# A change to a kernel

A Trainium2 kernel in Tile for eight cores. Each change is traced through the code before it is run; then its result is given, and at the end why.

## The inputs

From the reference program:

~~~python
D_MODEL = 1024
BATCH = 1
SEQ = 512
DEPTH = 2
GRID_W = 64
CTX_LEN = 256
CONV_WIDTH = 512
CONV_TAPS = 3
HG_WIDTH = 512
HG_HEADS = 4
HG_HEAD_DIM = HG_WIDTH // HG_HEADS
MIX_WIDTH = CONV_WIDTH + HG_WIDTH
PROJ_WIDTH = 3 * CONV_WIDTH + 5 * HG_WIDTH
PROJ_SPLITS = (CONV_WIDTH, 2 * CONV_WIDTH, 3 * CONV_WIDTH, 3 * CONV_WIDTH + HG_WIDTH, 3 * CONV_WIDTH + 2 * HG_WIDTH, 3 * CONV_WIDTH + 3 * HG_WIDTH, 3 * CONV_WIDTH + 4 * HG_WIDTH)
CTX_STATE_LO = 3 * CONV_WIDTH + HG_WIDTH
CTX_STATE_HI = 3 * CONV_WIDTH + 4 * HG_WIDTH
CHUNK = 16
N_GROUPS = 4
EXPERTS_PER_GROUP = 8
N_EXPERTS = N_GROUPS * EXPERTS_PER_GROUP
TOP_K = 2
D_EXPERT = 512
ROUTE_BLOCK = 128
N_MOD = 6
NORM_EPS = 1e-6
kernel_name = 'hybrid_conv_hgrn2_hmoe_dit'
_first_inputs = setup_float32
_narrow_inputs = setup_float32
~~~

The reference program's inputs, by name, type and shape, before any split over the cores:

~~~text
x: bfloat16 [1, 512, 1024]
c: bfloat16 [1, 1024]
ctx: bfloat16 [1, 256, 1024]
c_ctx: bfloat16 [1024]
norm_w: bfloat16 [2, 2, 1024]
w_ada: bfloat16 [2, 1024, 6144]
b_ada: bfloat16 [2, 6144]
w_in: bfloat16 [2, 1024, 4096]
conv_w: bfloat16 [2, 3, 512]
conv_norm_w: bfloat16 [2, 512]
hg_lb: bfloat16 [2, 2, 512]
hg_norm_w: bfloat16 [2, 128]
w_out: bfloat16 [2, 1024, 1024]
w_rg: bfloat16 [2, 1024, 4]
b_rg: bfloat16 [2, 4]
w_re: bfloat16 [2, 1024, 32]
b_re: bfloat16 [2, 32]
w_e_gu: bfloat16 [2, 32, 1024, 1024]
w_e_down: bfloat16 [2, 32, 512, 1024]
final_norm_w: bfloat16 [1024]
~~~

## The kernel

This version passes the check below. Parts that the changes do not touch are left out, as marked.

~~~python
import numpy as np
import ml_dtypes
import concourse.bass as bass
from concourse import mybir
F32 = mybir.dt.float32
BF = mybir.dt.bfloat16
U32 = mybir.dt.uint32
I32 = mybir.dt.int32
ACT = mybir.ActivationFunctionType
ALU = mybir.AluOpType
AX = mybir.AxisListType
DBG = None
NC = 8
GROUP = [list(range(NC))]
EPS = 1e-6
LOG_FLOOR = 2e-9
LEVELS = (64, 32, 16, 8)
NSET = 6
def input_shard_spec():
    A = ("core_a", "core_b", "hbm")
    return {
        "x": (None, A, None),
        "ctx": (None, A, None),
        "w_ada": (None, None, A),
        "b_ada": (None, A),
        "conv_w": (None, None, A),
        "hg_lb": (None, None, A),
        "w_e_gu": (None, A, None, None),
        "w_e_down": (None, A, None, None),
    }
def _const_tables():
# ... lines 32 to 34 left out
    W = np.zeros((n, 2, NSET, n), np.float32)
# ... lines 36 to 46 left out
    wo = np.zeros((n, 2, n), np.float32)
    wo[:, 0] = tau > t
    wo[:, 1] = tau < t
    ident = np.eye(n, dtype=np.float32)
# ... lines 51 to 65 left out
C_W = 0
C_WO = C_W + 2 * NSET * 128
C_SU = C_WO + 256
C_IOTA = C_SU + 128
C_MASK = C_IOTA + 128
C_ONES = C_MASK + 96
C_M128 = C_ONES + 128
C_CM = C_M128 + 128
C_END = C_CM + 128
R_FN = 0
R_HG = 8
R_CN = 10
R_LB = 18
R_CV = 20
R_C, R_CC, R_BA, R_NW = 0, 8, 16, 28
def kernel(tc, ins, outs):
    nc = tc.nc
    pid = nc.partition_id()
    out = outs[0]
    V, S, G, T = nc.vector, nc.scalar, nc.gpsimd, nc.tensor
    def dbg(name, ap):
        if DBG is None:
            return
        sh = list(ap.shape)
        d = nc.dram_tensor("dbg_" + name, sh, ap.dtype)
        DBG.append("dbg_" + name)
        nc.sync.dma_start(out=d.ap() if hasattr(d, "ap") and callable(getattr(d, "ap")) else d[tuple(slice(None) for _ in sh)], in_=ap)
    from contextlib import ExitStack
    with ExitStack() as es:
        ET = mybir.EngineType
# ... lines 96 to 100 left out
        class _Cur:
            def tile(self, *a, **k):
                return self.cur.tile(*a, **k)
# ... lines 104 to 108 left out
        def ps(shape, dt=F32, name="ps"):
            return pp.tile(shape, dt, name=name, tag="ps")
        vca = ipool.tile([60, 128], BF, name="vca")
        vec = cpool.tile([32, 128], BF, name="vec")
        ca = cpool.tile([128, 256], BF, name="ca")
        cb = cpool.tile([128, C_END], BF, name="cb")
        xin = ipool.tile([96, 1024], BF, name="xin")
        ta, tb = _const_tables()
        cadram = nc.inline_tensor(ta, name="catab")
        cdram = nc.inline_tensor(tb, name="ctab")
        wada0 = ipool.tile([128, 8, 768], BF, name="wada0")
# ... lines 120 to 130 left out
        hdram = nc.inline_tensor(np.array([[1.0, 0.0]] * 4 + [[0.0, 1.0]] * 4, np.float32), name="hvtab")
        hv01 = cpool.tile([64, 2], F32, name="hv01")
        ident = ca[:, 0:128]
        ones = cb[:, C_ONES:C_ONES + 128]
        def load_win(l, gate=None):
            w = wpool.tile([128, 8, 640], BF, name="win", tag="win")
            if gate is not None:
                gate(w[:, 0, 128:129])
            src = ins["w_in"][l].rearrange("(kt p) c -> p kt c", p=128)
            for dst, sec in ((128, 4), (192, 5), (0, 3), (64, 3), (384, 0), (448, 7), (512, 1), (576, 2)):
                nc.sync.dma_start(out=w[:, :, dst:dst + 64], in_=src[:, :, bass.ds(pid * 64 + sec * 512, 64)])
            nc.sync.dma_start(out=w[:, :, 256:384], in_=src[:, :, bass.ds((pid // 2) * 128 + 6 * 512, 128)])
            return w
        def load_wout(l, gate=None):
            wr = wpool.tile([128, 4, 1024], BF, name="wor", tag="wor")
            wc = wpool.tile([128, 4, 1024], BF, name="woc", tag="woc")
            if gate is not None:
                gate(wc[:, 0, 0:1])
            nc.sync.dma_start(out=wc[:], in_=ins["w_out"][l, 0:512, :].rearrange("(r p) d -> p r d", p=128))
            nc.sync.dma_start(out=wr[:], in_=ins["w_out"][l, 512:1024, :].rearrange("(h p) d -> p h d", p=128))
            wr36 = wpool.tile([128, 8, 36], BF, name="wr36", tag="wr36")
            nc.sync.dma_start(out=wr36[:, :, 0:4], in_=ins["w_rg"][l].rearrange("(kt p) c -> p kt c", p=128))
            nc.sync.dma_start(out=wr36[:, :, 4:36], in_=ins["w_re"][l].rearrange("(kt p) c -> p kt c", p=128))
            wrf = wpool.tile([128, 8, 36], F32, name="wrf", tag="wrf")
            brf = wpool.tile([128, 36], BF, name="brf", tag="brf")
            nc.sync.dma_start(out=brf[:, 0:4], in_=ins["b_rg"][l:l + 1, :].broadcast_to([128, 4]))
            nc.sync.dma_start(out=brf[:, 4:36], in_=ins["b_re"][l:l + 1, :].broadcast_to([128, 32]))
            return wr, wc, wrf, brf, wr36
        def load_expert(l, e, p, gate=None):
            gu = p.tile([128, 8, 1024], BF, name="gu", tag="gu", bufs=3 if p is epool else 1)
            dn = p.tile([128, 4, 1024], BF, name="dn", tag="dn", bufs=3 if p is epool else 1)
            if gate is not None:
                gate(gu[:, 0, 0:1])
            for h in range(2):
                nc.sync.dma_start(out=gu[:, 4 * h:4 * h + 4, :], in_=ins["w_e_gu"][l, e, 512 * h:512 * h + 512].rearrange("(kt p) c -> p kt c", p=128))
            nc.sync.dma_start(out=dn[:], in_=ins["w_e_down"][l, e].rearrange("(kt p) c -> p kt c", p=128))
            return gu, dn
        win = [load_win(0), None]
        nc.sync.dma_start(out=cb[:], in_=cdram[:, :])
        nc.sync.dma_start(out=hv01[:], in_=hdram[bass.ds(pid, 1), :].broadcast_to([64, 2]))
        nc.sync.dma_start(out=vec[R_FN:R_FN + 8, :], in_=ins["final_norm_w"].rearrange("(a p) -> a p", p=128))
        nc.sync.dma_start(out=vec[R_HG:R_HG + 2, :], in_=ins["hg_norm_w"][:, :])
        nc.sync.dma_start(out=vec[R_CN:R_CN + 8, :], in_=ins["conv_norm_w"].rearrange("l (r p) -> (l r) p", p=128))
        nc.sync.dma_start(out=vec[R_LB:R_LB + 2, :].rearrange("l (d c) -> l d c", d=2), in_=ins["hg_lb"].rearrange("d l c -> l d c"))
        nc.sync.dma_start(out=vec[R_CV:R_CV + 6, 0:64], in_=ins["conv_w"].rearrange("l t c -> (l t) c"))
        vap = ps([128, 60], BF)
        T.transpose(vap[:], vca[:], ca[0:60, 0:60])
        vat = cpool.tile([128, 60], F32, name="vat")
        V.tensor_copy(vat[:], vap[:])
        sc = cpool.tile([128, 8, 2], BF, name="sc")
        S.activation(sc[:], vat[:, R_C:R_C + 16].rearrange("p (v k) -> p k v", v=2), ACT.Silu)
        def ada(l, w):
            mine = cpool.tile([128, 12], F32, name="mine", tag="mine", bufs=2)
            p_ = ps([128, 6, 2])
            for j in range(6):
                for kt in range(8):
                    T.matmul(p_[:, j, :], lhsT=w[:, kt, j * 128:j * 128 + 128], rhs=sc[:, kt, :], start=(kt == 0), stop=(kt == 7))
            V.tensor_tensor(mine[:].rearrange("p (j v) -> p j v", v=2), p_[:], vat[:, R_BA + 6 * l:R_BA + 6 * l + 6].unsqueeze(2).broadcast_to([128, 6, 2]), op=ALU.add)
            return mine
        allm = [cpool.tile([128, 8, 12], F32, name="allm", tag="allm%d" % l) for l in range(2)]
        xT = cpool.tile([128, 8, 96], F32, name="xT")
# ... lines 192 to 195 left out
        epst = cpool.tile([128, 1], F32, name="epst")
        V.memset(epst[:], EPS)
        mine0 = ada(0, wada0)
        with tc.collective(replica_groups=GROUP, shared_outs=[allm[0][:]], sems=1) as cc:
            (recv,) = cc.sems
            inc = cc.remote_dma_broadcast_einops(allm[0][:], mine0[:], remote_sem=recv, repeat="R p f -> S p R f")
            cc.wait_inc(recv, inc, acquire=[allm[0][:]])
        init_es.close()
        def expand(l):
            al = allm[l][:].rearrange("p r (j v) -> p (r j) v", v=2)
            mods = {m: al[:, 8 * m:8 * m + 8, :] for m in (2, 5)}
            for i, (ms, mc) in enumerate(((0, 1), (3, 4))):
                a1 = cpool.tile([128, 8, 2], F32, name="a1", tag="a1_%d" % i, bufs=2)
                nw = vat[:, R_NW + 16 * l + 8 * i:R_NW + 16 * l + 8 * i + 8].unsqueeze(2).broadcast_to([128, 8, 2])
                V.scalar_tensor_tensor(a1[:], al[:, 8 * mc:8 * mc + 8, :], 1.0, nw, op0=ALU.add, op1=ALU.mult)
                mods["A%d" % i] = a1[:]
                mods["B%d" % i] = al[:, 8 * ms:8 * ms + 8, :]
            return mods
        def halves(nt):
            return [(0, 0, 64)] + ([(1, 64, 96)] if nt == 96 else [])
        def mtt(dst, src, mod, nt, op, k0=0, k1=8):
            for v, c0, c1 in halves(nt):
                V.tensor_tensor(dst[:, :, c0:c1], src[:, :, c0:c1], mod[:, k0:k1, v:v + 1].broadcast_to([128, k1 - k0, c1 - c0]), op=op)
        def rstd_of(ssps, dst):
            lnv = pool.tile(list(dst.shape), F32, name="lnv", tag="lnv%d" % dst.shape[-1])
            S.activation(lnv[:], ssps, ACT.Ln, bias=epst[0:dst.shape[0], :])
            S.activation(dst, lnv[:], ACT.Exp, scale=-0.5)
        def norm_stats(nt):
            S.preload_act_table_set("natural_log_exp_and_others")
            sq = pool.tile([128, 8, nt], BF, name="sq", tag="sq")
            S.activation(sq[:], xT[:, :, 0:nt], ACT.Square)
            p_ = ps([128, nt])
            for dt in range(8):
                T.matmul(p_[:], lhsT=ca[:, 128:256], rhs=sq[:, dt, :], start=(dt == 0), stop=(dt == 7))
            r = pool.tile([128, nt], F32, name="rstd", tag="rstd%d" % nt)
            rstd_of(p_[:], r[:])
            return r
        def normmod(mods, i, nt, dst, dstb):
            xn = pool.tile([128, 8, nt], F32, name="xn", tag="xn")
            r = norm_stats(nt)
            mtt(xn[:], xT[:, :, 0:nt], mods["A%d" % i], nt, ALU.mult)
            if i == 0:
                S.preload_act_table_set("silu_and_others")
            V.tensor_tensor(xn[:], xn[:], r[:].unsqueeze(1).broadcast_to([128, 8, nt]), op=ALU.mult)
            if dst is not None:
                mtt(dst, xn[:], mods["B%d" % i], nt, ALU.add)
                S.copy(dstb, dst)
            else:
                mtt(dstb, xn[:], mods["B%d" % i], nt, ALU.add)
        def mixer(l, every, mid):
            last = l == 1
            w = win[l]
            ntk = 64 if last else 96
            groups = ("lat",) if last else ("lat", "ctx")
            send = pool.tile([128, 8, 2, ntk], BF, name="send", tag="send")
            def tok_rhs(g, kt):
                return every[0][:, kt] if g == "lat" else every[1][:, kt]
            def tile_lhs(ti, kt):
                if ti < 4:
                    return every[0][:, kt, 2 * ti:2 * ti + 2, :]
                return every[1][:, kt, 4 * (ti - 4):4 * (ti - 4) + 4, :]
            lgf = pool.tile([128, 6, 128], BF, name="lgf", tag="lgf")
            kt_ = pool.tile([128, 6, 128], BF, name="ktok", tag="ktok")
            vt_ = pool.tile([128, 6, 128], BF, name="vtok", tag="vtok")
            th = pool.tile([128, 6, 128], F32, name="th", tag="th")
# ... lines 261 to 278 left out
            qc = pool.tile([128, 768], BF, name="qc", tag="qc")
            kc = pool.tile([128, 768], BF, name="kc", tag="kc")
            gpos = {"lat": (0, 512), "ctx": (512, 256)}
            for g in groups:
                o, n = gpos[g]
                p_ = ps([128, n])
                for kt in range(8):
                    T.matmul(p_[:], lhsT=w[:, kt, 128:256], rhs=tok_rhs(g, kt), start=(kt == 0), stop=(kt == 7))
                S.activation(kc[:, o:o + n], p_[:], ACT.Tanh, scale=0.5)
                if last:
                    V.tensor_scalar(kc[:, o:o + n], kc[:, o:o + n], lbv[:, 1:2], lbv[:, 2:3], op0=ALU.mult, op1=ALU.add)
                else:
                    V.tensor_scalar(kc[:, o:o + n], kc[:, o:o + n], -0.5, 0.5, op0=ALU.mult, op1=ALU.add)
# ... lines 292 to 294 left out
                sq = pool.tile([128, n], F32, name="sigq", tag="sigq")
                S.activation(sq[:], p_[:], ACT.Tanh, scale=0.5)
                V.scalar_tensor_tensor(qc[:, o:o + n], sq[:], 1.0, p_[:], op0=ALU.add, op1=ALU.mult)
            for g in groups:
                o, n = gpos[g]
                p1 = ps([128, n])
                for kt in range(8):
                    T.matmul(p1[:], lhsT=w[:, kt, 384:512], rhs=tok_rhs(g, kt), start=(kt == 0), stop=(kt == 7))
                p2 = ps([128, n])
                for kt in range(8):
                    T.matmul(p2[:], lhsT=w[:, kt, 512:640], rhs=tok_rhs(g, kt), start=(kt == 0), stop=(kt == 7))
                c0, c1 = (0, 64) if g == "lat" else (64, 96)
                sg = pool.tile([128, n], F32, name="sigg", tag="sigq")
                S.activation(sg[64:128, :], p1[64:128, :], ACT.Tanh, scale=0.5)
                V.scalar_tensor_tensor(send[64:128, :, 0, c0:c1], sg[64:128, :].rearrange("p (r t) -> p r t", r=8), 1.0, p1[64:128, :].rearrange("p (r t) -> p r t", r=8), op0=ALU.add, op1=ALU.mult)
                bgs = pool.tile([64, n], BF, name="bgs", tag="bgs")
                S.activation(bgs[:], p1[0:64, :], ACT.Copy)
                hvs = pool.tile([64, n], F32, name="hvs", tag="hvs")
                S.activation(hvs[:], p2[64:128, :], ACT.Copy)
                pc = ps([64, n])
                if g == "lat":
                    V.tensor_tensor(upl[:, 1:9, 1:65], p2[0:64, :].rearrange("p (r t) -> p r t", r=8), hvs[:].rearrange("p (r t) -> p r t", r=8), op=ALU.mult)
# ... lines 317 to 320 left out
                for i, (ap, di) in enumerate(taps):
                    T.matmul(pc[:], lhsT=dgs[l][:, di, :], rhs=ap, start=(i == 0), stop=(i == len(taps) - 1))
                V.tensor_tensor(send[0:64, :, 0, c0:c1], pc[:].rearrange("p (r t) -> p r t", r=8), bgs[:].rearrange("p (r t) -> p r t", r=8), op=ALU.mult)
            mid()
            big = pool.tile([128, 6144], BF, name="big", tag="big")
            S.preload_act_table_set("natural_log_exp_and_others")
            S.activation(lgf[:], th[:], ACT.Ln, scale=1.0 if last else 0.5)
            E = big[:, 0:3072].rearrange("p (s t c) -> p s t c", t=6, s=4)
            ED = big[:, 3072:4608].rearrange("p (a t c) -> p a t c", a=2, t=6)
            EI = big[:, 4608:5376].rearrange("p (t c) -> p t c", t=6)
            KO = big[:, 5376:6144].rearrange("p (t c) -> p t c", t=6)
            tiles = (0, 1, 2, 3) if last else (0, 1, 2, 3, 4, 5)
            for ti in tiles:
                pl = ps([128, 512])
                pd = ps([128, 256])
# ... lines 336 to 350 left out
            dch = pool.tile([128, 6], F32, name="dch", tag="dch")
            S.activation(dch[:], pt[:], ACT.Exp)
            eo = pool.tile([128, 6, 128], BF, name="eo", tag="eo")
            for d in range(2):
                p_ = ps([128, 6, 64])
                T.matmul(p_[:], lhsT=cb[:, C_WO + d * 128:C_WO + d * 128 + 128], rhs=lgf[:, :, d * 64:d * 64 + 64], start=True, stop=True)
                S.activation(eo[:, :, d * 64:d * 64 + 64], p_[:], ACT.Exp)
            V.tensor_tensor(KO, eo[:], kt_[:], op=ALU.mult)
            Sb = pool.tile([128, 6, 128], BF, name="Sb", tag="Sb")
            if not last:
                G.memset(Sb[0:64, 4, :], 0.0)
                G.memset(Sb[64:128, 5, :], 0.0)
            stp = None
            for i in range(5):
# ... lines 365 to 367 left out
                st = pool.tile([128, 128], F32, name="st", tag="st", bufs=3)
# ... lines 369 to 377 left out
            QD = pool.tile([128, 768], BF, name="QD", tag="QD")
            KD = pool.tile([128, 768], BF, name="KD", tag="KD")
            QI = pool.tile([128, 768], BF, name="QI", tag="QI")
            for g in groups:
# ... lines 382 to 386 left out
                    def half(ap, par):
                        return ap.rearrange("p t (b two h) -> p (t b) two h", two=2, h=H)[:, :, par, :]
# ... lines 389 to 412 left out
                c3 = pool.tile([128, 3, nt, 32], F32, name="c3", tag="c3")
                c1 = pool.tile([128, nt, 32], F32, name="c1", tag="c1")
# ... lines 415 to 419 left out
                P = pool.tile([128, nt, 128], BF, name="P", tag="P")
# ... lines 421 to 433 left out
        def combine(l, rx, wo, mods, nt):
            wr, wc, wrf, brf, wr36 = wo
            V.tensor_copy(wrf[:], wr36[:])
            o = pool.tile([128, 4, nt], F32, name="osum", tag="osum")
            rv = rx[:].rearrange("p (h two) a t -> p h two a t", two=2)
            V.tensor_tensor(o[:], rv[:, :, 0, 1, 0:nt], rv[:, :, 1, 1, 0:nt], op=ALU.add)
            sqo = pool.tile([128, 4, nt], BF, name="sqo", tag="sqo")
            S.activation(sqo[:], o[:], ACT.Square)
            sqc = pool.tile([128, 8, nt], BF, name="sqc", tag="sqc")
            S.activation(sqc[0:64], rx[0:64, :, 0, 0:nt], ACT.Square)
            p_ = ps([128, 4, nt])
            T.matmul(p_[:], lhsT=cb[:, C_M128:C_M128 + 128], rhs=sqo[:], start=True, stop=True)
            p2 = ps([64, nt])
            for r in range(8):
                T.matmul(p2[:], lhsT=cb[0:64, C_CM:C_CM + 64], rhs=sqc[0:64, r, :], start=(r == 0), stop=(r == 7))
            rso = pool.tile([128, 4, nt], F32, name="rso", tag="rso")
            rsc = pool.tile([64, nt], F32, name="rsc", tag="rsc")
            rstd_of(p_[:], rso[:])
            rstd_of(p2[:], rsc[:])
            yr = pool.tile([128, 4, nt], BF, name="yr", tag="yr")
            yc = pool.tile([128, 4, nt], BF, name="yc", tag="yc")
            V.tensor_tensor(o[:], o[:], rso[:], op=ALU.mult)
            V.scalar_tensor_tensor(yr[0:64], o[0:64], vt[0:64, R_HG + l:R_HG + l + 1], rv[64:128, :, 0, 0, 0:nt], op0=ALU.mult, op1=ALU.mult)
            V.scalar_tensor_tensor(yr[64:128], o[64:128], vt[64:128, R_HG + l:R_HG + l + 1], rv[64:128, :, 1, 0, 0:nt], op0=ALU.mult, op1=ALU.mult)
            for b in range(2):
                V.tensor_tensor(yc[64 * b:64 * b + 64], rv[0:64, :, b, 0, 0:nt], rsc[:].unsqueeze(1).broadcast_to([64, 4, nt]), op=ALU.mult)
            for hf in range(2):
                p_ = ps([128, 4, 128])
                for j in range(4):
                    dt = hf * 4 + j
                    for r in range(4):
                        T.matmul(p_[:, j, 0:nt], lhsT=wc[:, r, dt * 128:dt * 128 + 128], rhs=yc[:, r, :], start=(r == 0), stop=False)
                    for h in range(4):
                        T.matmul(p_[:, j, 0:nt], lhsT=wr[:, h, dt * 128:dt * 128 + 128], rhs=yr[:, h, :], start=False, stop=(h == 3))
                tm = pool.tile([128, 4, nt], F32, name="tm", tag="tm", bufs=2)
                mtt(tm[:], p_[:, :, 0:nt], mods[2], nt, ALU.mult, hf * 4, hf * 4 + 4)
                V.tensor_tensor(xT[:, hf * 4:hf * 4 + 4, 0:nt], xT[:, hf * 4:hf * 4 + 4, 0:nt], tm[:], op=ALU.add)
        iota32 = cpool.tile([128, 32], F32, name="iota32")
        Lg = cpool.tile([128, 8], F32, name="Lg")
        V.memset(Lg[:], -3e38)
        def route(l, h2f, wo, nt, hs):
# ... lines 475 to 478 left out
            Le = pool.tile([nt, 32], F32, name="Le", tag="Le")
            V.tensor_tensor(Lg[0:nt, 0:4], p_[:, 0:4], brf[0:nt, 0:4], op=ALU.add)
            V.tensor_tensor(Le[:], p_[:, 4:36], brf[0:nt, 4:36], op=ALU.add)
            g8 = pool.tile([nt, 8], F32, name="g8", tag="g8")
            gi = pool.tile([nt, 8], U32, name="gi", tag="gi")
            V.max(g8[:], Lg[0:nt, :])
            V.max_index(gi[:], g8[:], Lg[0:nt, :])
            sm = pool.tile([nt, 16], F32, name="sm", tag="sm")
            V.tensor_copy(sm[:, 0:1], gi[:, 0:1])
            V.tensor_scalar(sm[:, 1:2], g8[:, 0:1], -1.0, None, op0=ALU.mult)
            eg = pool.tile([nt, 4], F32, name="eg", tag="eg")
            S.activation(eg[:], Lg[0:nt, 0:4], ACT.Exp, bias=sm[:, 1:2], accum_out=sm[:, 2:3])
            V.reciprocal(sm[:, 3:4], sm[:, 2:3])
            oh = pool.tile([nt, 4], F32, name="oh", tag="oh")
            V.tensor_scalar(oh[:], iota32[0:nt, 0:4], sm[:, 0:1], -1e30, op0=ALU.not_equal, op1=ALU.mult)
            Lm = pool.tile([nt, 4, 8], F32, name="Lm", tag="Lm")
            V.tensor_tensor(Lm[:], Le[:].rearrange("p (g e) -> p g e", g=4), oh[:].unsqueeze(2).broadcast_to([nt, 4, 8]), op=ALU.add)
            m8 = pool.tile([nt, 8], F32, name="m8", tag="m8")
            mi = pool.tile([nt, 8], U32, name="mi", tag="mi")
# ... lines 498 to 507 left out
            ga = pool.tile([nt, 32], F32, name="ga", tag="ga")
            gb = pool.tile([nt, 32], F32, name="gb", tag="gb")
# ... lines 510 to 512 left out
        iotap = cpool.tile([128, 1], F32, name="iotap")
        io32 = cb[:, C_IOTA:C_IOTA + 128]
        NS = 3
        def plan(l, gall, nt, mp):
            mg = pool.tile([nt, 8, 4], F32, name="mg", tag="mg")
            V.tensor_copy(mg[:], gall[:, :, bass.ds(pid * 4, 4)])
            sel = pool.tile([nt, 8, 4], BF, name="sel", tag="sel")
# ... lines 520 to 527 left out
            ci = pool.tile([128, 4], I32, name="ci", tag="ci")
            V.tensor_scalar(ci[:], pcn[:], 127.0, None, op0=ALU.add)
            V.tensor_scalar(ci[:], ci[:], 7, None, op0=ALU.arith_shift_right)
            xe = pool.tile([128, 4], F32, name="xe", tag="xe")
            V.tensor_scalar(xe[:], ci[:], -1.0, 0.0, op0=ALU.add, op1=ALU.max)
            bend = pool.tile([128, 5], F32, name="bend", tag="bend")
# ... lines 534 to 536 left out
            em = pool.tile([128, 3, 16], F32, name="em", tag="em")
            for e in range(3):
                V.tensor_scalar(em[:, e, :], io32[:, 0:16], bend[:, e + 1:e + 2], None, op0=ALU.is_ge)
            ireg = mp.tile([128, 32], I32, name="ireg", tag="ireg")
            bf = pool.tile([128, 16], F32, name="bf", tag="bf")
# ... lines 542 to 550 left out
            nm = pool.tile([128, 4], F32, name="nm", tag="nm")
# ... lines 552 to 556 left out
            pos = pool.tile([nt, 8, 4], F32, name="pos", tag="pos")
            V.tensor_copy(pos[:], pz[:])
            pd = pool.tile([nt, 8, 4], I32, name="pd", tag="pd")
            V.tensor_copy(pd[:], pz[:])
            V.tensor_scalar(pd[:], pd[:], 7, None, op0=ALU.arith_shift_right)
            pdf = pool.tile([nt, 8, 4], F32, name="pdf", tag="pdf")
# ... lines 563 to 567 left out
            spill = pool.tile([nt, 8, 4], F32, name="spill", tag="spill")
            V.tensor_scalar(spill[:], pdf[:], 0.0, None, op0=ALU.is_gt)
            off = pool.tile([nt, 4], F32, name="off", tag="off")
            V.tensor_tensor(off[:], bend[0:nt, 0:4], io32[0:nt, 0:4], op=ALU.subtract)
            V.tensor_scalar(off[:], off[:], 3.0, None, op0=ALU.add)
            blk = pool.tile([nt, 8, 4], F32, name="blk", tag="blk")
# ... lines 574 to 576 left out
            B = pool.tile([nt, 8, 4, 128], BF, name="Boh", tag="Boh")
            posb = pool.tile([nt, 32], BF, name="posb", tag="posb")
# ... lines 579 to 582 left out
            A = pool.tile([nt, 32, 4, 16], BF, name="Aoh", tag="Aoh")
# ... lines 584 to 590 left out
            tf = mp.tile([128, 4, 16], F32, name="tf", tag="tf")
            V.tensor_copy(tf[:], pt[:].rearrange("p (a b) -> p a b", b=16))
            tk = pool.tile([128, 16], F32, name="tk", tag="tk")
            V.tensor_tensor(tk[:], tf[:, 0, :], tf[:, 1, :], op=ALU.add)
            tok = mp.tile([128, 16], U32, name="tok", tag="tok")
            V.tensor_copy(tok[:], tk[:])
            dum = pool.tile([128, 1], F32, name="dum", tag="dum")
            V.tensor_scalar(dum[:], iotap[:], float(8 * nt), None, op0=ALU.add)
            un = pool.tile([128, 16], F32, name="un", tag="un")
            V.tensor_scalar(un[:], tf[:, 3, :], 0.0, dum[:], op0=ALU.is_equal, op1=ALU.mult)
            sidx = mp.tile([128, 16], U32, name="sidx", tag="sidx")
            V.tensor_tensor(sidx[:], un[:], tk[:], op=ALU.add)
            return tok, sidx, tf[:, 2, :], ireg
        def gather(h2d, tokc):
            xr = pool.tile([128, 1024], BF, name="xr", tag="rows", bufs=5)
            G.indirect_dma_start(out=xr[:], out_offset=None, in_=h2d[:, :], in_offset=bass.IndirectOffsetOnAxis(ap=tokc, axis=0))
            p_ = ps([128, 8, 128], BF)
            for k in range(8):
                T.transpose(p_[:, k, :], xr[:, k * 128:k * 128 + 128], ident)
            return p_
        def scatter(part, sidc, Y):
            G.indirect_dma_start(out=part[:, :], out_offset=bass.IndirectOffsetOnAxis(ap=sidc, axis=0), in_=Y[:], in_offset=None, compute_op=ALU.add)
        def block(l, h2d, part, tokc, sidc, gate, gu, dn):
            p_ = gather(h2d, tokc)
            xs = pool.tile([128, 8, 128], BF, name="yb", tag="rows", bufs=5)
# ... lines 616 to 621 left out
            ht = pool.tile([128, 4, 512], BF, name="hT", tag="hT")
# ... lines 623 to 629 left out
            Y = pool.tile([128, 1024], BF, name="Y", tag="rows", bufs=5)
# ... lines 631 to 636 left out
        def moe(l, h2d, part, tabs, nt, ex, done, mp, gathered):
# ... lines 638 to 644 left out
            def dyn(eng, e, ap):
                return ap.shape_from_register(eng.shape_register(e))
            xs = pool.tile([128, 4, 8, 512], BF, name="xs", tag="xs")
            sa = [pool.tile([128, 512], BF, name="sa", tag="sa%d" % i) for i in range(2)]
            su = [pool.tile([128, 512], BF, name="su", tag="su%d" % i) for i in range(2)]
# ... lines 650 to 658 left out
            def scat(j, src):
                p_ = ps([128, 8, 128], BF)
                for k in range(8):
                    T.transpose(p_[:, k, :], src[:, k, :], ident)
                Y = pool.tile([128, 1024], BF, name="Y", tag="rows", bufs=5)
                pf_ = p_[:].rearrange("p k c -> p (k c)")
                S.activation(Y[:, 0:512], pf_[:, 0:512], ACT.Copy, scale=gate[:, j:j + 1])
                V.tensor_scalar(Y[:, 512:1024], pf_[:, 512:1024], gate[:, j:j + 1], None, op0=ALU.mult)
                scatter(part, sidx[:, j:j + 1], Y)
            def up(e):
                gu, dn = ex[e]
                hT = pool.tile([128, 4, 512], BF, name="hT", tag="hT")
# ... lines 671 to 680 left out
            def down(e, hT):
                gu, dn = ex[e]
                for dt in range(8):
                    py = ps([128, 512])
                    for ft in range(4):
                        T.matmul(dyn(T, e, py[:]), lhsT=dn[:, ft, dt * 128:dt * 128 + 128], rhs=dyn(T, e, hT[:, ft, :]), start=(ft == 0), stop=(ft == 3))
                    if dt % 2:
                        S.activation(dyn(S, e, xs[:, e, dt, :]), dyn(S, e, py[:]), ACT.Copy)
                    else:
                        V.tensor_copy(dyn(V, e, xs[:, e, dt, :]), dyn(V, e, py[:]))
                done(e)
# ... lines 692 to 696 left out
            for j in range(4, 4 + NS):
                yb = pool.tile([128, 8, 128], BF, name="yb", tag="rows", bufs=5)
# ... lines 699 to 701 left out
            with tc.For_i(0, nx) as i:
                ev = nc.values_load(ireg[0:1, bass.ds(i + 16 + NS, 1)], engines=(ET.SP,), min_val=0, max_val=3)
                gu = mp.tile([128, 8, 1024], BF, name="gu", tag="gu")
                dn = mp.tile([128, 4, 1024], BF, name="dn", tag="dn")
# ... lines 706 to 708 left out
                t1 = pool.tile([128, 1], U32, name="t1", tag="t1")
                s1 = pool.tile([128, 1], U32, name="s1", tag="s1")
                g1 = pool.tile([128, 1], F32, name="g1", tag="g1")
# ... lines 712 to 715 left out
        QL = cpool.tile([128, 4, 6, 128], BF, name="QL")
        KL = cpool.tile([128, 4, 6, 128], BF, name="KL")
        G.memset(QL[:], 0.0)
        G.memset(KL[:], 0.0)
        upl = cpool.tile([64, 10, 66], BF, name="upl")
        upc = cpool.tile([64, 258], BF, name="upc")
        G.memset(upl[:], 0.0)
        G.memset(upc[:], 0.0)
        vt = cpool.tile([128, 32], F32, name="vt")
        rofc = [cpool.tile([128, 32], BF, name="rofc", tag="rofc%d" % l) for l in range(2)]
        zt0 = cpool.tile([128, 1024], BF, name="zt")
        lbv = cpool.tile([128, 3], F32, name="lbv")
        lbrow = cpool.tile([128, 2, 128], F32, name="lbrow")
        def after(dep):
            return lambda ap: V.tensor_copy(ap[0:1] if dep.shape[0] == 1 else ap, dep)
        for l in range(2):
            last = l == 1
            nt = 64 if last else 96
            mods = expand(l)
            with tc.sbuf_pool(name="mix%d" % l, bufs=1) as pool.cur:
                hb = pool.tile([128, 8, 96], BF, name="hb", tag="hb")
                normmod(mods, 0, 96, None, hb[:])
                evl = pool.tile([128, 8, 8, 64], BF, name="evl", tag="evl")
                evc = pool.tile([128, 8, 8, 32], BF, name="evc", tag="evc")
                every = (evl, evc)
                with tc.collective(replica_groups=GROUP, shared_outs=[evl[:], evc[:]], sems=1) as cc:
                    (recv,) = cc.sems
                    inc = cc.remote_dma_broadcast_einops(evl[:], hb[:, :, 0:64], remote_sem=recv, repeat="R p k t -> S p k R t")
                    inc += cc.remote_dma_broadcast_einops(evc[:], hb[:, :, 64:96], remote_sem=recv, repeat="R p k t -> S p k R t")
                    cc.wait_inc(recv, inc, acquire=[evl[:], evc[:]])
                if l == 0:
                    V.tensor_copy(iota32[:], cb[:, C_IOTA:C_IOTA + 32])
                    for l_, n_ in ((0, 96), (1, 64)):
                        V.tensor_scalar(rofc[l_][:].rearrange("p (r e) -> p r e", e=4), iota32[:, 0:8].unsqueeze(2).broadcast_to([128, 8, 4]), float(n_), None, op0=ALU.mult)
# ... lines 750 to 756 left out
                    lbd = pool.tile([128, 1], F32, name="lbd", tag="lbd")
                    V.tensor_tensor(lbd[:], vt[:, R_LB + 1:R_LB + 2], vt[:, R_LB:R_LB + 1], op=ALU.subtract)
                    lbt = pool.tile([128, 1], F32, name="lbt", tag="lbt")
# ... lines 760 to 763 left out
                    onesf = pool.tile([128, 128], F32, name="onesf", tag="onesf")
                    V.memset(onesf[:], 1.0)
                    for j in range(2):
                        dg = pool.tile([128, 128], F32, name="dg", tag="dg")
# ... lines 768 to 771 left out
                    def conv_diags(l):
                        cw = cpool.tile([64, 7], F32, name="cw", tag="cw%d" % l)
                        w0 = vt[0:64, R_CV + 3 * l:R_CV + 3 * l + 1]
                        w1 = vt[0:64, R_CV + 3 * l + 1:R_CV + 3 * l + 2]
                        w2 = vt[0:64, R_CV + 3 * l + 2:R_CV + 3 * l + 3]
                        V.tensor_scalar(cw[:, 0:1], w0, hv01[:, 0:1], None, op0=ALU.mult)
                        V.tensor_scalar(cw[:, 1:2], w2, hv01[:, 0:1], None, op0=ALU.mult)
                        V.tensor_scalar(cw[:, 2:3], w0, hv01[:, 1:2], None, op0=ALU.mult)
                        V.tensor_scalar(cw[:, 3:4], w2, hv01[:, 1:2], None, op0=ALU.mult)
                        V.tensor_copy(cw[:, 4:5], w1)
                        V.tensor_copy(cw[:, 5:6], w0)
                        V.tensor_copy(cw[:, 6:7], w2)
                        dgs = cpool.tile([64, 7, 64], BF, name="dgs", tag="dgs%d" % l)
                        for i in range(7):
                            V.tensor_scalar(dgs[:, i, :], ca[0:64, 0:64], cw[:, i:i + 1], None, op0=ALU.mult)
                        return dgs
                    dgs = [conv_diags(0), conv_diags(1)]
                    wada1 = pool.tile([128, 6144], BF, name="wada1", tag="big")
# ... lines 790 to 798 left out
                wr, wc = wo[0:2]
                for r in range(4):
                    V.tensor_scalar(wc[:, r, :], wc[:, r, :], vt[:, R_CN + 4 * l + r:R_CN + 4 * l + r + 1], None, op0=ALU.mult)
                dbg("evl%d" % l, evl[:])
                dbg("evc%d" % l, evc[:])
                def mid():
                    if l == 0:
                        mine.append(ada(1, wada1))
                mine = []
                send = mixer(l, every, mid)
                if l == 0:
                    mine1 = mine[0]
                    h2d, part = [], []
                    for l_, n_ in ((0, 96), (1, 64)):
                        h2d.append(nc.dram_tensor("h2d%d" % l_, [8 * n_, 1024], BF))
                        part.append(nc.dram_tensor("part%d" % l_, [8 * n_ + 128, 1024], BF))
                rx = pool.tile([128, 8, 2, nt], BF, name="rx", tag="rx")
                with tc.collective(replica_groups=GROUP, shared_outs=[rx[:]], sems=1) as cc:
                    (recv,) = cc.sems
                    inc = cc.remote_dma_broadcast_einops(rx[:].rearrange("p r a t -> p r (a t)"), send[:].rearrange("p r a t -> p r (a t)"), remote_sem=recv, rearrange="R p S f -> S p R f")
                    cc.wait_inc(recv, inc, acquire=[rx[:]])
                dbg("rx%d" % l, rx[:])
                if l == 0:
                    G.memset(zt0[:], 0.0)
                def zero(l_, n_):
                    nc.sync.dma_start(out=part[l_][:, :].rearrange("(a p) f -> p a f", p=128), in_=zt0[:].unsqueeze(1).broadcast_to([128, (8 * n_ + 128) // 128, 1024]))
                if l == 0:
# ... lines 826 to 829 left out
                    win[1] = load_win(1)
# ... lines 831 to 836 left out
            with tc.sbuf_pool(name="rt%d" % l, bufs=1) as pool.cur:
                wo_ = wo
                h2f = pool.tile([128, 8, nt], F32, name="h2f", tag="h2f")
                h2b = pool.tile([128, 8, nt], BF, name="h2b", tag="h2b")
                normmod(mods, 1, nt, h2f[:], h2b[:])
                hs = pool.tile([nt, 1024], BF, name="hs", tag="hs")
# ... lines 843 to 846 left out
                gm = pool.tile([nt, 32], BF, name="gm", tag="gm")
                gall = pool.tile([nt, 8, 32], BF, name="gall", tag="gall")
                route(l, h2f, wo_, nt, gm)
                S.preload_act_table_set("silu_and_others")
                with tc.collective(replica_groups=GROUP, shared_outs=[hd[:, :], gall[:]] + ([allm[1][:]] if l == 0 else []), sems=3) as cc:
                    i1 = cc.remote_dma_broadcast_einops(hd[:, :], hs[:], remote_sem=cc.sems[0], repeat="R p f -> S (R p) f")
                    i2_ = cc.remote_dma_broadcast_einops(gall[:], gm[:], remote_sem=cc.sems[1], repeat="R p f -> S p R f")
                    if l == 0:
                        i3 = cc.remote_dma_broadcast_einops(allm[1][:], mine1[:], remote_sem=cc.sems[2], repeat="R p f -> S p R f")
                    cc.wait_inc(cc.sems[1], i2_, acquire=[gall[:]])
                    cc.wait_inc(cc.sems[0], i1, acquire=[hd[:, :]])
                    if l == 0:
                        cc.wait_inc(cc.sems[2], i3, acquire=[allm[1][:]])
                ex.append(load_expert(l, 3, mp, gate=after(gall[0:1, 0, 0:1])))
                tabs = plan(l, gall, nt, mp)
            with tc.sbuf_pool(name="blk%d" % l, bufs=1) as pool.cur:
                def gathered(dep):
                    if l == 0:
                        nwo.append(load_wout(1, gate=after(dep)))
                def done(e):
                    if l == 0 and e == 0:
                        nxt.append(load_expert(1, e, epool))
# ... lines 869 to 876 left out
                rf = mp.tile([128, 8, 1024], BF, name="rf", tag="gu")[0:nt]
                with tc.collective(replica_groups=GROUP, shared_outs=[rf], sems=1) as cc:
                    (recv,) = cc.sems
                    inc = cc.remote_dma_broadcast_einops(rf, pt_[0:8 * nt, :], remote_sem=recv, rearrange="R (S p) f -> S p R f")
                    cc.wait_inc(recv, inc, acquire=[rf])
                for hf in range(2):
                    p_ = ps([128, 4, nt])
# ... lines 884 to 887 left out
                    tm = pool.tile([128, 4, nt], F32, name="tm", tag="tm", bufs=2)
# ... lines 889 to 895 left out
        xn = pool.tile([128, 8, 64], F32, name="xn", tag="xn")
        V.tensor_tensor(xn[:], xT[:, :, 0:64], r[:].unsqueeze(1).broadcast_to([128, 8, 64]), op=ALU.mult)
        yb = pool.tile([128, 8, 64], BF, name="yb", tag="yb")
        V.tensor_tensor(yb[:], xn[:], vt[:, R_FN:R_FN + 8].unsqueeze(2).broadcast_to([128, 8, 64]), op=ALU.mult)
        p_ = ps([64, 8, 128], BF)
        for dt in range(8):
            T.transpose(p_[:, dt, :], yb[:, dt, :], ident)
        ys = pool.tile([64, 1024], BF, name="ys", tag="ys")
        S.copy(ys[:], p_[:].rearrange("p k c -> p (k c)"))
        ya = pool.tile([64, 8, 1024], BF, name="ya", tag="ya")
        with tc.collective(replica_groups=GROUP, shared_outs=[ya[:]], sems=1) as cc:
            (recv,) = cc.sems
            inc = cc.remote_dma_broadcast_einops(ya[:], ys[:], remote_sem=recv, repeat="R p f -> S p R f")
            cc.wait_inc(recv, inc, acquire=[ya[:]])
        nc.sync.dma_start(out=out[0].rearrange("(r p) d -> p r d", p=64), in_=ya[:])
~~~

## The check

Each version is built for the chip and then run in the instruction-level simulator with its race detector on. The run must end, and the outputs must be finite and agree with the reference within bounds. A version can fail by a data race, a semaphore race, a deadlock, NaN or inf, wrong values, a read of memory that it has not written, or a refusal by the build. The simulator fills memory that was never written with NaN and refuses most reads of bytes that still belong to an earlier tile. Tile gives a tile its slot at its first write; tiles of one tag take their slots in the order in which the code first writes them, while other ready work may be reordered; a deadlock over slots is found when the kernel is built.

## Change 1, to the kernel above

~~~diff
--- before.py
+++ after.py
@@ -137,10 +137,15 @@
             if gate is not None:
                 gate(w[:, 0, 128:129])
             src = ins["w_in"][l].rearrange("(kt p) c -> p kt c", p=128)
-            for dst, sec in ((128, 4), (192, 5), (0, 3), (64, 3), (384, 0), (448, 7), (512, 1), (576, 2)):
+            for dst, sec in ((128, 4), (192, 5)):
                 nc.sync.dma_start(out=w[:, :, dst:dst + 64], in_=src[:, :, bass.ds(pid * 64 + sec * 512, 64)])
             nc.sync.dma_start(out=w[:, :, 256:384], in_=src[:, :, bass.ds((pid // 2) * 128 + 6 * 512, 128)])
-            return w
+            def rest(gate=None):
+                if gate is not None:
+                    gate(w[:, 0, 0:1])
+                for dst, sec in ((0, 3), (64, 3), (384, 0), (448, 7), (512, 1), (576, 2)):
+                    nc.sync.dma_start(out=w[:, :, dst:dst + 64], in_=src[:, :, bass.ds(pid * 64 + sec * 512, 64)])
+            return w, rest
         def load_wout(l, gate=None):
             wr = wpool.tile([128, 4, 1024], BF, name="wor", tag="wor")
             wc = wpool.tile([128, 4, 1024], BF, name="woc", tag="woc")
@@ -165,14 +170,16 @@
                 nc.sync.dma_start(out=gu[:, 4 * h:4 * h + 4, :], in_=ins["w_e_gu"][l, e, 512 * h:512 * h + 512].rearrange("(kt p) c -> p kt c", p=128))
             nc.sync.dma_start(out=dn[:], in_=ins["w_e_down"][l, e].rearrange("(kt p) c -> p kt c", p=128))
             return gu, dn
-        win = [load_win(0), None]
-        nc.sync.dma_start(out=cb[:], in_=cdram[:, :])
-        nc.sync.dma_start(out=hv01[:], in_=hdram[bass.ds(pid, 1), :].broadcast_to([64, 2]))
-        nc.sync.dma_start(out=vec[R_FN:R_FN + 8, :], in_=ins["final_norm_w"].rearrange("(a p) -> a p", p=128))
-        nc.sync.dma_start(out=vec[R_HG:R_HG + 2, :], in_=ins["hg_norm_w"][:, :])
-        nc.sync.dma_start(out=vec[R_CN:R_CN + 8, :], in_=ins["conv_norm_w"].rearrange("l (r p) -> (l r) p", p=128))
-        nc.sync.dma_start(out=vec[R_LB:R_LB + 2, :].rearrange("l (d c) -> l d c", d=2), in_=ins["hg_lb"].rearrange("d l c -> l d c"))
-        nc.sync.dma_start(out=vec[R_CV:R_CV + 6, 0:64], in_=ins["conv_w"].rearrange("l t c -> (l t) c"))
+        win0, win0_rest = load_win(0)
+        win = [win0, None]
+        def late_loads():
+            nc.sync.dma_start(out=cb[:], in_=cdram[:, :])
+            nc.sync.dma_start(out=hv01[:], in_=hdram[bass.ds(pid, 1), :].broadcast_to([64, 2]))
+            nc.sync.dma_start(out=vec[R_FN:R_FN + 8, :], in_=ins["final_norm_w"].rearrange("(a p) -> a p", p=128))
+            nc.sync.dma_start(out=vec[R_HG:R_HG + 2, :], in_=ins["hg_norm_w"][:, :])
+            nc.sync.dma_start(out=vec[R_CN:R_CN + 8, :], in_=ins["conv_norm_w"].rearrange("l (r p) -> (l r) p", p=128))
+            nc.sync.dma_start(out=vec[R_LB:R_LB + 2, :].rearrange("l (d c) -> l d c", d=2), in_=ins["hg_lb"].rearrange("d l c -> l d c"))
+            nc.sync.dma_start(out=vec[R_CV:R_CV + 6, 0:64], in_=ins["conv_w"].rearrange("l t c -> (l t) c"))
         vap = ps([128, 60], BF)
         T.transpose(vap[:], vca[:], ca[0:60, 0:60])
         vat = cpool.tile([128, 60], F32, name="vat")
@@ -242,7 +249,7 @@
                 S.copy(dstb, dst)
             else:
                 mtt(dstb, xn[:], mods["B%d" % i], nt, ALU.add)
-        def mixer(l, every, mid):
+        def mixer(l, every, early, mid, wo):
             last = l == 1
             w = win[l]
             ntk = 64 if last else 96
@@ -279,38 +286,42 @@
             qc = pool.tile([128, 768], BF, name="qc", tag="qc")
             kc = pool.tile([128, 768], BF, name="kc", tag="kc")
             gpos = {"lat": (0, 512), "ctx": (512, 256)}
+            tiles = (0, 1, 2, 3) if last else (0, 1, 2, 3, 4, 5)
+            nkc = 128 * len(tiles)
             for g in groups:
                 o, n = gpos[g]
-                p_ = ps([128, n])
-                for kt in range(8):
-                    T.matmul(p_[:], lhsT=w[:, kt, 128:256], rhs=tok_rhs(g, kt), start=(kt == 0), stop=(kt == 7))
-                S.activation(kc[:, o:o + n], p_[:], ACT.Tanh, scale=0.5)
-                if last:
-                    V.tensor_scalar(kc[:, o:o + n], kc[:, o:o + n], lbv[:, 1:2], lbv[:, 2:3], op0=ALU.mult, op1=ALU.add)
-                else:
-                    V.tensor_scalar(kc[:, o:o + n], kc[:, o:o + n], -0.5, 0.5, op0=ALU.mult, op1=ALU.add)
                 p_ = ps([128, n])
                 for kt in range(8):
                     T.matmul(p_[:], lhsT=w[:, kt, 0:128], rhs=tok_rhs(g, kt), start=(kt == 0), stop=(kt == 7))
                 sq = pool.tile([128, n], F32, name="sigq", tag="sigq")
                 S.activation(sq[:], p_[:], ACT.Tanh, scale=0.5)
                 V.scalar_tensor_tensor(qc[:, o:o + n], sq[:], 1.0, p_[:], op0=ALU.add, op1=ALU.mult)
+            pk = ps([128, 6, 128], BF)
+            for ti in tiles:
+                T.transpose(pk[:, ti, :], kt_[:, ti, :], ident)
+            V.tensor_copy(kc[:, 0:nkc], pk[:, 0:len(tiles), :].rearrange("p t c -> p (t c)"))
+            early()
+            bgt = {}
             for g in groups:
                 o, n = gpos[g]
                 p1 = ps([128, n])
                 for kt in range(8):
                     T.matmul(p1[:], lhsT=w[:, kt, 384:512], rhs=tok_rhs(g, kt), start=(kt == 0), stop=(kt == 7))
-                p2 = ps([128, n])
-                for kt in range(8):
-                    T.matmul(p2[:], lhsT=w[:, kt, 512:640], rhs=tok_rhs(g, kt), start=(kt == 0), stop=(kt == 7))
                 c0, c1 = (0, 64) if g == "lat" else (64, 96)
                 sg = pool.tile([128, n], F32, name="sigg", tag="sigq")
                 S.activation(sg[64:128, :], p1[64:128, :], ACT.Tanh, scale=0.5)
                 V.scalar_tensor_tensor(send[64:128, :, 0, c0:c1], sg[64:128, :].rearrange("p (r t) -> p r t", r=8), 1.0, p1[64:128, :].rearrange("p (r t) -> p r t", r=8), op0=ALU.add, op1=ALU.mult)
-                bgs = pool.tile([64, n], BF, name="bgs", tag="bgs")
-                S.activation(bgs[:], p1[0:64, :], ACT.Copy)
+                bgs = pool.tile([64, n], BF, name="bgs", tag="bgs" + g)
+                V.tensor_copy(bgs[:], p1[0:64, :])
+                bgt[g] = bgs
+            def conv(g):
+                o, n = gpos[g]
+                c0, c1 = (0, 64) if g == "lat" else (64, 96)
+                p2 = ps([128, n])
+                for kt in range(8):
+                    T.matmul(p2[:], lhsT=w[:, kt, 512:640], rhs=tok_rhs(g, kt), start=(kt == 0), stop=(kt == 7))
                 hvs = pool.tile([64, n], F32, name="hvs", tag="hvs")
-                S.activation(hvs[:], p2[64:128, :], ACT.Copy)
+                V.tensor_copy(hvs[:], p2[64:128, :])
                 pc = ps([64, n])
                 if g == "lat":
                     V.tensor_tensor(upl[:, 1:9, 1:65], p2[0:64, :].rearrange("p (r t) -> p r t", r=8), hvs[:].rearrange("p (r t) -> p r t", r=8), op=ALU.mult)
@@ -320,16 +331,16 @@
                     taps = [(upc[:, 1:257], 4), (upc[:, 0:256], 5), (upc[:, 2:258], 6)]
                 for i, (ap, di) in enumerate(taps):
                     T.matmul(pc[:], lhsT=dgs[l][:, di, :], rhs=ap, start=(i == 0), stop=(i == len(taps) - 1))
-                V.tensor_tensor(send[0:64, :, 0, c0:c1], pc[:].rearrange("p (r t) -> p r t", r=8), bgs[:].rearrange("p (r t) -> p r t", r=8), op=ALU.mult)
+                V.tensor_tensor(send[0:64, :, 0, c0:c1], pc[:].rearrange("p (r t) -> p r t", r=8), bgt[g][:].rearrange("p (r t) -> p r t", r=8), op=ALU.mult)
+            S.preload_act_table_set("natural_log_exp_and_others")
+            S.activation(lgf[:], th[:], ACT.Ln, scale=1.0 if last else 0.5)
+            conv("lat")
             mid()
             big = pool.tile([128, 6144], BF, name="big", tag="big")
-            S.preload_act_table_set("natural_log_exp_and_others")
-            S.activation(lgf[:], th[:], ACT.Ln, scale=1.0 if last else 0.5)
             E = big[:, 0:3072].rearrange("p (s t c) -> p s t c", t=6, s=4)
             ED = big[:, 3072:4608].rearrange("p (a t c) -> p a t c", a=2, t=6)
             EI = big[:, 4608:5376].rearrange("p (t c) -> p t c", t=6)
             KO = big[:, 5376:6144].rearrange("p (t c) -> p t c", t=6)
-            tiles = (0, 1, 2, 3) if last else (0, 1, 2, 3, 4, 5)
             for ti in tiles:
                 pl = ps([128, 512])
                 pd = ps([128, 256])
@@ -356,6 +367,11 @@
                 T.matmul(p_[:], lhsT=cb[:, C_WO + d * 128:C_WO + d * 128 + 128], rhs=lgf[:, :, d * 64:d * 64 + 64], start=True, stop=True)
                 S.activation(eo[:, :, d * 64:d * 64 + 64], p_[:], ACT.Exp)
             V.tensor_tensor(KO, eo[:], kt_[:], op=ALU.mult)
+            if not last:
+                conv("ctx")
+            wc = wo[1]
+            for r in range(4):
+                V.tensor_scalar(wc[:, r, :], wc[:, r, :], vt[:, R_CN + 4 * l + r:R_CN + 4 * l + r + 1], None, op0=ALU.mult)
             Sb = pool.tile([128, 6, 128], BF, name="Sb", tag="Sb")
             if not last:
                 G.memset(Sb[0:64, 4, :], 0.0)
@@ -726,6 +742,7 @@
         zt0 = cpool.tile([128, 1024], BF, name="zt")
         lbv = cpool.tile([128, 3], F32, name="lbv")
         lbrow = cpool.tile([128, 2, 128], F32, name="lbrow")
+        dgs = []
         def after(dep):
             return lambda ap: V.tensor_copy(ap[0:1] if dep.shape[0] == 1 else ap, dep)
         for l in range(2):
@@ -743,7 +760,7 @@
                     inc = cc.remote_dma_broadcast_einops(evl[:], hb[:, :, 0:64], remote_sem=recv, repeat="R p k t -> S p k R t")
                     inc += cc.remote_dma_broadcast_einops(evc[:], hb[:, :, 64:96], remote_sem=recv, repeat="R p k t -> S p k R t")
                     cc.wait_inc(recv, inc, acquire=[evl[:], evc[:]])
-                if l == 0:
+                def setup():
                     V.tensor_copy(iota32[:], cb[:, C_IOTA:C_IOTA + 32])
                     for l_, n_ in ((0, 96), (1, 64)):
                         V.tensor_scalar(rofc[l_][:].rearrange("p (r e) -> p r e", e=4), iota32[:, 0:8].unsqueeze(2).broadcast_to([128, 8, 4]), float(n_), None, op0=ALU.mult)
@@ -785,7 +802,10 @@
                         for i in range(7):
                             V.tensor_scalar(dgs[:, i, :], ca[0:64, 0:64], cw[:, i:i + 1], None, op0=ALU.mult)
                         return dgs
-                    dgs = [conv_diags(0), conv_diags(1)]
+                    dgs.extend([conv_diags(0), conv_diags(1)])
+                if l == 0:
+                    win0_rest(after(evc[:, 0, 0, 0:1]))
+                    late_loads()
                     wada1 = pool.tile([128, 6144], BF, name="wada1", tag="big")
                     after(evc[:, 0, 0, 0:1])(wada1[:, 0:1])
                     wada1 = wada1[:].rearrange("p (k c) -> p k c", k=8)
@@ -796,16 +816,16 @@
                     ex = [load_expert(l, e, epool) for e in range(3)]
                 else:
                     ex += [load_expert(l, e, epool, gate=after(evc[:, 0, 0, 0:1])) for e in (1, 2)]
-                wr, wc = wo[0:2]
-                for r in range(4):
-                    V.tensor_scalar(wc[:, r, :], wc[:, r, :], vt[:, R_CN + 4 * l + r:R_CN + 4 * l + r + 1], None, op0=ALU.mult)
                 dbg("evl%d" % l, evl[:])
                 dbg("evc%d" % l, evc[:])
+                def early():
+                    if l == 0:
+                        setup()
                 def mid():
                     if l == 0:
                         mine.append(ada(1, wada1))
                 mine = []
-                send = mixer(l, every, mid)
+                send = mixer(l, every, early, mid, wo)
                 if l == 0:
                     mine1 = mine[0]
                     h2d, part = [], []
@@ -827,7 +847,8 @@
                     V.memset(zt0[:, 0:1], 0.0)
                     zero(0, 96)
                     zero(1, 64)
-                    win[1] = load_win(1)
+                    win[1], r_ = load_win(1)
+                    r_()
                 combine(l, rx, wo, mods, nt)
                 dbg("xmid%d" % l, xT[:])
             moe_es = ExitStack()
@@ -902,9 +923,11 @@
             T.transpose(p_[:, dt, :], yb[:, dt, :], ident)
         ys = pool.tile([64, 1024], BF, name="ys", tag="ys")
         S.copy(ys[:], p_[:].rearrange("p k c -> p (k c)"))
-        ya = pool.tile([64, 8, 1024], BF, name="ya", tag="ya")
-        with tc.collective(replica_groups=GROUP, shared_outs=[ya[:]], sems=1) as cc:
-            (recv,) = cc.sems
-            inc = cc.remote_dma_broadcast_einops(ya[:], ys[:], remote_sem=recv, repeat="R p f -> S p R f")
-            cc.wait_inc(recv, inc, acquire=[ya[:]])
-        nc.sync.dma_start(out=out[0].rearrange("(r p) d -> p r d", p=64), in_=ya[:])
+        ya = pool.tile([64, 2, 8, 512], BF, name="ya", tag="ya")
+        with tc.collective(replica_groups=GROUP, shared_outs=[ya[:, h] for h in range(2)], sems=2) as cc:
+            incs = [cc.remote_dma_broadcast_einops(ya[:, h], ys[:, 512 * h:512 * h + 512], remote_sem=cc.sems[h], repeat="R p f -> S p R f") for h in range(2)]
+            for h in range(2):
+                cc.wait_inc(cc.sems[h], incs[h], acquire=[ya[:, h]])
+        ov = out[0].rearrange("(r p) (h d) -> h p r d", p=64, h=2)
+        nc.sync.dma_start(out=ov[0], in_=ya[:, 0])
+        nc.scalar.dma_start(out=ov[1], in_=ya[:, 1])
~~~

### Trace

1. Hunks, in the diff's order.
 - `load_win`: loads columns 128:384 at once. It returns `w, rest`; `rest` optionally gates on `w[:, 0, 0:1]` and loads 0:128 and 384:640.
 - Start-up: the loads of `cb`, `hv01` and `vec` move into `late_loads()`.
 - `mixer` signature gains `early` and `wo`.
 - Mixer front: the feature-major K matmuls go. `pk` (PSUM, [128,6,128] BF) holds transposes of `kt_`, copied to `kc[:, 0:nkc]`. `early()` follows, and `bgs` gets tags `bgslat`/`bgsctx`.
 - `conv(g)` becomes a function; the two PSUM copies move from ScalarE to VectorE.
 - `lgf` moves before `mid()`, and `tiles` moves up.
 - After `KO`: `conv("ctx")`, and the `wc` scaling in place.
 - `dgs = []` at kernel level; set-up becomes `setup()`, which extends it.
 - l == 0: `win0_rest(after(evc...))`, then `late_loads()`.
 - The old `wc` scaling block goes; `early` is passed.
 - `win[1], r_ = load_win(1)`, then `r_()`.
 - Tail: `ya` is [64,2,8,512], with two broadcasts, two semaphores and two output DMAs, one from ScalarE's queue.

2. Is every column of `win` written before it is read? The early part covers 128:192, 192:256 and 256:384. `rest` covers 0:64, 64:128, 384:448, 448:512, 512:576 and 576:640. Together that is 0:640 without gap or overlap. The section numbers are the removed tuple's own. For l == 1, `r_()` follows directly. For l == 0, `win0_rest` is traced before `mixer`, so the readers `w[:, kt, 0:128]`, `384:512` and `512:640` depend on it. Covered.

3. Can the gate deadlock? `after(evc[:, 0, 0, 0:1])` makes VectorE copy a [128,1] BF operand into `w[:, 0, 0:1]`; the DMA of 0:64 then overwrites that column and waits for the copy. The copy waits only for `cc.wait_inc(recv, inc, acquire=[evl[:], evc[:]])`, traced earlier. What feeds that collective is `hb`, from `xT`, `vat`, `ca` and `allm`; on the printed lines none needs a load behind the gate. SP may sit on the gate, but only later work stands behind it. No cycle.

4. Does anything read `cb`, `hv01` or `vec` before `late_loads()`? `vap` uses `vca` and `ca`. `norm_stats` uses `ca[:, 128:256]`. `ada` uses `sc` and `vat`. `ones = cb[...]` and `io32` are only views. Lines 120-130 and 192-195 are left out; the verdict does not rest on them. The readers of `vec` and `hv01` sit in `setup()`, called through `early()` inside `mixer`, after `late_loads()` in code order. The semaphores Tile derives from that order cover the landing.

5. Does something read `setup()`'s products before `early()`? `iota32` and `rofc` serve routing and planning, later. `dgs[l]` is read in `conv`, called after `early()`. `vt` is read in the `wc` scaling, after `KO`. `lbv` and `lbrow`: by l == 1 layer 0 has filled them. Lines 261-278 are left out.

6. Python scope: `dgs` inside `conv_diags` is a local tile; `dgs.extend(...)` in `setup` has no local assignment of that name, so it reaches the kernel's list. The list becomes [layer 0, layer 1], matching `dgs[l]`. `conv` sets its own `o, n, c0, c1`, so the later `c1 = pool.tile(...)` cannot disturb it. `pool.cur` is still the mix pool when `setup` allocates.

7. Does `pk` give the old `kc`? `kt_` is [token, tile, channel]. `T.transpose(pk[:, ti, :], kt_[:, ti, :], ident)` gives [channel, token]. `tile_lhs` takes two ranks of 64 tokens for ti 0..3 and four ranks of 32 for ti 4 and 5, so token columns are 0:512 latent and 512:768 context, as `gpos` says. First trip fills columns 0:128, a middle one (ti 2) 256:384, the last (ti 5) 640:768. For l == 1, `nkc` is 512, which is all the old group loop wrote.

8. Is the value the same? Old `kc` for l == 0 was 0.5 − 0.5·tanh. The lines that fill `kt_` are left out. `KO = eo * kt_` feeds the state while `kc` feeds the in-tile product, so both are used as the same key. Nothing printed contradicts an equal scale.

9. PSUM legality of `pk`: 6·128·2 = 1536 bytes, one bank. The Trainium skill's PSUM page says a 2-byte transpose writes pairs as 4-byte words and lands correctly for unit step and even runs; each run is 128 elements at a 256-byte offset. VectorE may read BF from PSUM.

10. Engine swaps: `V.tensor_copy(hvs[:], p2[64:128, :])` has a single PSUM input and an SBUF output starting at partition 0, both quadrant starts. `V.tensor_copy(bgs[:], p1[0:64, :])` is plain. ScalarE and VectorE both read `p1`; Tile serialises same-bank access.

11. `bgs` lifetimes: both groups' tiles now live past the loop. Under one tag with one slot the context write would wait for a later `conv("lat")`; separate tags avoid that. Growth is 512 bytes per partition. `hvs` is reused by the second `conv` after the first has consumed it. `upl` and `upc` are distinct.

12. Is `lgf` early safe? Its input `th` comes from the mixer front. The remaining Tanh uses precede it, so the preload of the log/exp set is not undone. `big` shares its tag with `wada1`, whose last reader is `ada` in `mid()`, still traced before `big` is first written.

13. `wc` scaling: `wo[1]` is `wc` by `return wr, wc, ...`. It runs once per layer, r = 0..3, before `combine` reads `wc`. It is no longer done outside, so not twice.

14. `send`: rows 0:64 are written by `conv("lat")` at 0:64 and `conv("ctx")` at 64:96 for l == 0; l == 1 has width 64. All of section 0 is written before `rx` is exchanged.

15. Tail: `ya[:, h]` is [64,8,512], filled from `ys[:, 512h:512h+512]`. Each wait acquires its own half on its own semaphore, so no increment of one can satisfy the other. `ov` has shape [2,64,8,512]; `ov[0]` is columns 0:512 and `ov[1]` 512:1024. The output regions are disjoint, and ScalarE's queue is a legal HWDGE issuer.

16. Weighing: no fault follows from the printed lines. The riskiest new access is `kc` taken from `kt_`, whose scale rests on left-out lines; the layout closes by `tile_lhs` and the scale is consistent with `V.tensor_tensor(KO, eo[:], kt_[:], op=ALU.mult)`. Next is the delayed `cb`/`vec`, closed by `late_loads()` standing before `mixer`. The forecast is a pass.

Verdict before the run: it passes the check (chance of passing: 82 in 100).

### Result

The version passed the check.

## Why change 1 passed

A near version deadlocked:

~~~text
concourse.bass_interp.DeadlockException: Deadlock detected!
Tile big_511 (needed by I-539, InstActivation from kernel.py::351) is waiting for a slot of tag 'big' (without tag= or offset=, a tile's tag is its name) of pool 'mix0' (bufs=1); all of that tag's slots are held by wada1_290.
Tile ps_573 (needed by I-575, InstMatmult from kernel.py::349) is waiting for a slot of tag 'ps' (without tag= or offset=, a tile's tag is its name) of pool 'ps' (bufs=8); all of that tag's slots are held by ps_533, ps_534, ps_543, ps_544, ps_553, ps_554, ps_563, ps_564.
If the tiles on a line above must be live at the same time, raise bufs= for their tag or give some of them another tag.
[cut]
~~~

From that version to this one:

~~~diff
--- before.py
+++ after.py
@@ -250,5 +250,5 @@
             else:
                 mtt(dstb, xn[:], mods["B%d" % i], nt, ALU.add)
-        def mixer(l, every, early, mid):
+        def mixer(l, every, early, mid, wo):
             last = l == 1
             w = win[l]
@@ -333,12 +333,13 @@
                     T.matmul(pc[:], lhsT=dgs[l][:, di, :], rhs=ap, start=(i == 0), stop=(i == len(taps) - 1))
                 V.tensor_tensor(send[0:64, :, 0, c0:c1], pc[:].rearrange("p (r t) -> p r t", r=8), bgt[g][:].rearrange("p (r t) -> p r t", r=8), op=ALU.mult)
-            big = pool.tile([128, 6144], BF, name="big", tag="big")
             S.preload_act_table_set("natural_log_exp_and_others")
             S.activation(lgf[:], th[:], ACT.Ln, scale=1.0 if last else 0.5)
+            conv("lat")
+            mid()
+            big = pool.tile([128, 6144], BF, name="big", tag="big")
             E = big[:, 0:3072].rearrange("p (s t c) -> p s t c", t=6, s=4)
             ED = big[:, 3072:4608].rearrange("p (a t c) -> p a t c", a=2, t=6)
             EI = big[:, 4608:5376].rearrange("p (t c) -> p t c", t=6)
             KO = big[:, 5376:6144].rearrange("p (t c) -> p t c", t=6)
-            conv("lat")
             for ti in tiles:
                 pl = ps([128, 512])
@@ -369,5 +370,7 @@
             if not last:
                 conv("ctx")
-            mid()
+            wc = wo[1]
+            for r in range(4):
+                V.tensor_scalar(wc[:, r, :], wc[:, r, :], vt[:, R_CN + 4 * l + r:R_CN + 4 * l + r + 1], None, op0=ALU.mult)
             Sb = pool.tile([128, 6, 128], BF, name="Sb", tag="Sb")
             if not last:
@@ -822,9 +825,6 @@
                     if l == 0:
                         mine.append(ada(1, wada1))
-                    wc = wo[1]
-                    for r in range(4):
-                        V.tensor_scalar(wc[:, r, :], wc[:, r, :], vt[:, R_CN + 4 * l + r:R_CN + 4 * l + r + 1], None, op0=ALU.mult)
                 mine = []
-                send = mixer(l, every, early, mid)
+                send = mixer(l, every, early, mid, wo)
                 if l == 0:
                     mine1 = mine[0]
~~~

The easiest place to break was tag `big` of pool `mix0`, which has `bufs=1` and is shared by `wada1` and `big`. `wada1` holds that slot from its gate write until its last reader, the matmuls of `ada(1, wada1)` called from `mid()`. Here `mid()` stands before `big = pool.tile(...)` and so before every write of `big`. The slot is therefore released by instructions that need nothing from `big`.

The near version called `mid()` only after `conv("ctx")`, behind the tile loop and the `KO` product, both of which write `big`. The build's message shows the result: `big_511` waits for the slot "held by wada1_290", and the eight `ps` slots are held while `ps_573` waits. The readers that would free `wada1`, the matmuls of `ada` in `mid()`, come later in code, and their own `ps` tile is first written behind the blocked ones, since tiles of one tag are first written in code order. The rule comes from the message and from Tile's slot order. That deadlock stops the build, so no program reaches a chip.

`late_loads()`, `win0_rest` and the transposed `kc` also close in order: writers are traced before readers. The gate writes of `win0_rest` and `wada1` wait only on `evc`; `late_loads()` has no gate.

The trace in hindsight. The forecast was right. Step 12 decided it: it names the shared tag and that `ada` in `mid()` is "still traced before `big` is first written", the very order the near version broke. It did not follow what would happen otherwise, through the `ps` slots.

Two details hold on a recount. In step 10, "both quadrant starts" is said of "SBUF output starting at partition 0" and input 64, which is true. Step 11's "Growth is 512 bytes per partition" recounts as 256 columns of BF, 512 bytes, also true.

Step 4 claims too much with "the verdict does not rest on them": lines 192-195 stand after the old loads of `cb`, `hv01` and `vec` and before `late_loads()`, so a read of one of these there would have come before its load.

The result settles the doubt in step 8, the scale of `kc` against `kt_`, which rested on left-out lines; also steps 4 and 5, which left lines 120-130, 192-195 and 261-278 unread.

To carry over. When a change moves a call that holds the last reads of a tile sharing a one-slot tag, check that those reads still stand in code before the first write of the tag's next tile, and that they need no slot held by work waiting for it.
